# A change to a kernel

A Trainium2 kernel in raw Bass. Each change is traced through the code before it is run; then its result is given, and at the end why.

## The inputs

From the reference program:

~~~python
D_MODEL = 1024
BATCH = 1
SEQ = 512
DEPTH = 1
MEM_LEN = 256
POOL_WINDOWS = (2, 4, 8, 16)
POOL_GROUPS = 4
POOL_GROUP_DIM = D_MODEL // 8
POOL_DIM = POOL_GROUPS * POOL_GROUP_DIM
MLA_HEADS = 8
QK_NOPE_DIM = 128
QK_ROPE_DIM = 64
V_HEAD_DIM = 128
Q_LORA_RANK = 384
KV_LORA_RANK = 256
MLA_V_DIM = MLA_HEADS * V_HEAD_DIM
ROPE_THETA = 10000.0
Q_BLOCK = 128
XATTN_HEADS = 4
XATTN_HEAD_DIM = 128
XATTN_DIM = XATTN_HEADS * XATTN_HEAD_DIM
N_BRANCHES = 3
IN_SPLIT_SIZES = (POOL_DIM, Q_LORA_RANK, KV_LORA_RANK, QK_ROPE_DIM, XATTN_DIM, N_BRANCHES * D_MODEL)
D_IN = sum(IN_SPLIT_SIZES)
N_GROUPS = 4
EXPERTS_PER_GROUP = 8
N_EXPERTS = N_GROUPS * EXPERTS_PER_GROUP
TOP_K = 2
D_EXPERT = D_MODEL // 4
MOE_BLOCK = 128
RMS_EPS = 1e-6
NEG_INF = -1e30
DEPTH_2 = 2
HEAD_DIM = 64
A_Q_HEADS = 8
A_KV_HEADS = 2
WINDOW = 128
B_HEADS = 8
WIN_ROWS = 8
WIN_COLS = 16
QCOLS = 16
KCOLS = QCOLS + WIN_COLS
C_Q_HEADS = 8
C_KV_HEADS = 2
A_Q = A_Q_HEADS * HEAD_DIM
BRANCH_WIDTH = A_Q
def setup_inputs(seed=0):
    out = dict(first_inputs(seed))
    for name, value in second_inputs(seed + 1).items():
        if name != "x":
            out[name + "_2"] = value
    return out
def setup_inputs(seed=0):
    import zlib
    import numpy as np
    out = dict(_drawn_inputs(seed))
    spreads = {}
    factors = {'gate_b': 3.481,
     'q_norm_g': 3.494,
     'mem_norm_g': 3.924,
     'b_router_group': 5.914,
     'b_router_expert': 4.364,
     'ffn1_norm_2': 4.73,
     'mix_norm_2': 8.0,
     'sink_a_2': 8.0,
     'rpb_b_2': 6.037,
     'qnorm_c_2': 8.0,
     'knorm_c_2': 8.0,
     'ffn2_norm_2': 4.974,
     'final_norm_2': 2.728}
    for name, (base, spread) in spreads.items():
        noise = np.random.default_rng([zlib.crc32(name.encode()), seed]).standard_normal(out[name].shape)
        drawn = base * np.exp(spread * noise) if base else spread * noise
        out[name] = __import__('jax').numpy.asarray(drawn.astype(out[name].dtype))
    for name, factor in factors.items():
        out[name] = (out[name] * factor).astype(out[name].dtype)
    return out
~~~

## The kernel

This version passes the check below. Parts that the changes do not touch are left out, as marked.

~~~python
import math
from contextlib import ExitStack, contextmanager
import numpy as np
import concourse.bass as bass
from concourse import mybir
F32 = mybir.dt.float32
F32R = mybir.dt.float32r
I32 = mybir.dt.int32
ALU = mybir.AluOpType
ACT = mybir.ActivationFunctionType
AX = mybir.AxisListType
P = 128
# ... lines 13 to 18 left out
HALF = L // 2
# ... lines 20 to 22 left out
NEG = -1e30
# ... lines 24 to 29 left out
GATE, UP, DOWN = "gate", "up", "down"
PLAN = []
# ... lines 32 to 35 left out
PAIRS = len(PLAN)
UNIT_PAIRS = N_FF // 2
CHAINED = 1
BLOCK = QUAD * P
ORDER = [k + QUAD * high for k in range(QUAD) for high in range(2)]
def deep_of(number):
    kind, g, _ = PLAN[number % PAIRS]
    return GROUPS[g] // 2 if kind == DOWN else QUAD
def unit_pair_of(number):
    _, g, j = PLAN[number % PAIRS]
    return UNIT_PAIRS * (number // PAIRS) + sum(GROUPS[:g]) // 2 + j
# ... lines 47 to 58 left out
BRANCH_CHUNKS = 4
# ... lines 60 to 88 left out
class Tally:
# ... lines 90 to 112 left out
    def loop(self, eng, times, first=0, **per):
        per = {(("acc", int(k[3:])) if k.startswith("acc") else k): v for k, v in per.items()}
        assert per["panel"] % 2 == 0, "a loop's body takes panels from both slots alike"
        before = dict(self.n)
# ... lines 117 to 156 left out
        self.opens, self.closes, self.to, self.sink = opens, closes, to, sink
class Product:
    def __init__(self, bank, opens, acts, low):
        self.bank, self.opens, self.acts, self.low = bank, opens, acts, low
EDGE, W_BANK, V_BANK, Q_BANK, EDGE_ODD = range(5)
# ... lines 162 to 164 left out
A11, S1, S2, A12, S3, S4, A22 = range(7)
RAW = {A11: 0, A12: 2, A22: 3}
C11, C22, C12, C21 = range(4)
# ... lines 168 to 173 left out
        self.table, self.sink, self.opens, self.closes, self.to, self.late = table, sink, opens, closes, to, late
# ... lines 175 to 188 left out
def build(nc, mem, x, meta, positions, tables, g1, g2, tab, w8, wp, wexp, y, rows_in, rows_out):
# ... lines 190 to 192 left out
    def sem(name):
        return ctx.enter_context(nc.semaphore(name))
    with ctx:
        X = sb("X", [P, DC, L])
        at = nc.sbuf_base
        h_hi = sb("h_hi", [P, DC, L], F32R)
        e_h_hi = nc.alloc_sbuf_tensor_at("e_h_hi", [P, 2 * W_COLS], F32, offset=at)
        at = nc.sbuf_base
        h_lo = sb("h_lo", [P, DC, L], F32R)
        e_h_lo = nc.alloc_sbuf_tensor_at("e_h_lo", [P, 2 * W_COLS], F32, offset=at)
        at = nc.sbuf_base
# ... lines 204 to 207 left out
        at = nc.sbuf_base
# ... lines 209 to 212 left out
        at = nc.sbuf_base
# ... lines 214 to 217 left out
        at = nc.sbuf_base
# ... lines 219 to 222 left out
        at = nc.sbuf_base
        w_hi = sb("w_hi", [P, 2, PANEL * P], F32R)
        e_w_hi = nc.alloc_sbuf_tensor_at("e_w_hi", [P, W_COLS], F32, offset=at)
        at = nc.sbuf_base
# ... lines 227 to 229 left out
        at = nc.sbuf_base
# ... lines 231 to 236 left out
        at = nc.sbuf_base
# ... lines 238 to 241 left out
        at = nc.sbuf_base
# ... lines 243 to 246 left out
        at = nc.sbuf_base
# ... lines 248 to 250 left out
        at = nc.sbuf_base
# ... lines 252 to 266 left out
        ps = ctx.enter_context(nc.psum_tensor("ps", [P, 2 * N_ACC, BANK], F32))
# ... lines 268 to 271 left out
        n_route = COLUMNS["before"][0] + P - route_at
# ... lines 273 to 326 left out
        t_one = sem("t_one")
# ... lines 328 to 333 left out
        pair_hi = sem("pair_hi")
        pair_lo_pool = sem("pair_lo_pool")
        pair_lo_dve = sem("pair_lo_dve")
        s_one = sem("s_one")
        s_two = sem("s_two")
        s_three = sem("s_three")
        s_four = sem("s_four")
        product_done = sem("product_done")
        w_begun = sem("w_begun")
        fifth_kept = sem("fifth_kept")
# ... lines 344 to 349 stand in the diff
        v_scaled = sem("v_scaled")
        b_ready = sem("b_ready")
        picked_used = sem("picked_used")
        v_ready = sem("v_ready")
        v_hi = sem("v_hi")
        x_squared = sem("x_squared")
        x_hi = sem("x_hi")
        root_inverse = sem("root_inverse")
# ... lines 358 to 395 left out
        def grouped_pairs(kind, meta=True):
# ... lines 397 to 399 left out
            for j in range(4):
                for i in range(4):
# ... lines 402 to 406 left out
                    elif i < 2:
# ... lines 408 to 410 left out
                    pairs.append(Pair(
# ... lines 412 to 415 left out
                        sink=(lambda h, j=j: 4 * h + j) if windowed else None, opens=i == 0, closes=i == 3, to=j,
                        late=j == 3, turns=turns))
# ... lines 418 to 470 left out
        inverse = kb[:, 0, :]
# ... lines 472 to 507 left out
        def stretch(tile, at, n=E_COLS):
# ... lines 509 to 549 left out
        def chained(number):
            return number % PAIRS < PAIRS - 1 or number // PAIRS == CHAINED
        def opening(number):
            return number == 0 or not chained(number - 1)
# ... lines 554 to 574 left out
        def v_halves(m, first=False):
            src = e_h_hi if first else flat(merged[:, 1:5, :])
            return src[:, 0:8 * m].rearrange("p (a c) -> p a c", c=m)
        def v_staged(m):
            return staged[:, 0:8 * m].rearrange("p (a c) -> p a c", c=m)
# ... lines 580 to 593 left out
        fifth_product = s_all[:, 2 * L + BLOCK:2 * L + BLOCK + HALF]
        def bank_of(number, bank):
            return EDGE_ODD if bank == EDGE and number % 2 else bank
        def corner_at(number, one, m):
            return ps[:, bank_of(number, CORNER[one][2]), 0:m]
        def silu_at(one, m):
            row, half = CORNER[one][0:2]
            return s_all[:, HALF * (2 * row + half):HALF * (2 * row + half) + m]
# ... lines 602 to 606 left out
        def _(pe):
# ... lines 608 to 802 left out
            def merge(n, o_at, deep, written=None, at=0):
                chunks = 2 * BRANCH_CHUNKS if deep else BRANCH_CHUNKS
# ... lines 805 to 1054 left out
            def unit_pair(number, n, first, behind):
# ... lines 1056 to 1059 left out
                late = kind == DOWN and j == 0
                made = 3 * (units_ready(number) - 1)
                for i, one in enumerate(PRODUCTS):
# ... lines 1063 to 1078 left out
                    if i == S3:
                        pe.wait_ge(q_begun, number + 1)
                    if i == A22:
                        pe.wait_ge(v_added, number + 1)
                    if first and i in (A11, S2, A12):
                        pe.wait_ge(b_ready, 3 * QUAD * step + {A11: 10, S2: 11, A12: 12}[i])
# ... lines 1085 to 1105 left out
                    if late:
                        pe.wait_ge(hid_ready, made + {A11: 1, S1: 1, S2: 2, A12: 3, S3: 2, S4: 3, A22: 3}[i])
# ... lines 1108 to 1110 left out
                    ins.then_inc(product_done, 1)
# ... lines 1112 to 1124 left out
            def mixer(n, at, taken):
# ... lines 1126 to 1128 left out
                for kind in "abc":
# ... lines 1130 to 1145 left out
                    else:
# ... lines 1147 to 1165 left out
                        if kind == "a":
                            pe.wait_ge(corner_taken, taken)
# ... lines 1168 to 1195 left out
            pe.wait_ge(corner_taken, 4 * 4 * PAIRS)
            norm_sum(SEQ)
        @block.scalar
        def _(act):
            T = Tally()
            def split(m, count, width=PANEL):
                slot = m % 2
                act.wait_ge(raw_in[slot], 16 * count + 16)
                act.activation(w_hi[:, slot, 0:width * P], raw[:, slot, 0:width * P], ACT.Copy).then_inc(hi_done, 1)
# ... lines 1205 to 1215 left out
            def norm(n, n_squares=0, src=None, of=D, to_h=False, to=None):
# ... lines 1217 to 1222 left out
                if to_h:
                    for c in range(DC):
                        act.wait_ge(normed_chunk, T.next("normed"))
                        act.activation(h_hi[:, c, 0:n], t32[:, 2 * (c % 2), 0:n], ACT.Copy).then_inc(normed_hi, 1)
            def attention(steps, kind, base=0):
# ... lines 1228 to 1240 left out
                def turned(t):
# ... lines 1242 to 1246 left out
                    act.activation(pT[:, t % 2, 0:n, 0:s.M], out, ACT.Copy).then_inc(acc_free[ACC_T], 1)
                def high_out(s):
                    b, k = full(ACC_O)
                    T.next("o_hi")
                    act.activation(hid_hi[out_chunk(kind, base, s)], ps[:, 2 * ACC_O + s.to:2 * ACC_O + s.to + 1, :],
                                   ACT.Copy).then_inc(out_hi_done, 1)
# ... lines 1253 to 1260 left out
            def paired_attention(pairs, shape):
# ... lines 1262 to 1268 left out
                def keep(t):
# ... lines 1270 to 1274 left out
                    act.activation(out, src, ACT.Copy).then_inc(p_copied[1], 1)
                def keep_inverse(t):
                    if pairs[t].to == "meta":
                        full(ACC_T)
                        n, src = pairs[t].M, ps[:, 2 * ACC_T + 1, 3 * P:3 * P + pairs[t].M]
                        act.activation(meta_spread(n), src, ACT.Copy).then_inc(p_spread, 1)
                    else:
                        full(ACC_O)
                        act.activation(spread[:, 0:BANK], ps[:, 2 * ACC_O + 1, :], ACT.Copy).then_inc(p_spread, 1)
# ... lines 1284 to 1328 left out
            for c in range(DC):
# ... lines 1330 to 1333 left out
                act.activation(h_hi[:, c, 0:SEQ], t32[:, 2 * (c % 2), 0:SEQ], ACT.Copy).then_inc(normed_hi, 1)
# ... lines 1335 to 1340 left out
            for c in range(DC):
                act.wait_ge(normed_chunk, T.next("normed"))
                act.activation(hid4_hi[:, MEM * c:MEM * (c + 1)], t32[:, 2 * (c % 2), 0:MEM], ACT.Copy).then_inc(normed_hi, 1)
# ... lines 1344 to 1385 left out
            for d in range(DC):
# ... lines 1387 to 1392 left out
                act.activation(h_hi[:, d, 0:SEQ], t32[:, 2 * (d % 2), 0:SEQ], ACT.Copy).then_inc(normed_hi, 1)
            b, k = full()
            T.next("panel")
            act.activation(logits_turned, ps[0:N_GROUPS + EXPERTS, 2 * b, :], ACT.Copy).then_inc(acc_free[b], 1)
# ... lines 1397 to 1400 left out
            for t in range(4):
# ... lines 1402 to 1407 left out
                act.activation(h_rows[t], acc_flat(t), ACT.Copy, scale=token_root[:, t:t + 1]).then_inc(acc_free[t], 1)
# ... lines 1409 to 1411 left out
            def keep_rows(s):
# ... lines 1413 to 1415 left out
                act.activation(y_rows[s % 2], acc_flat(2), ACT.Copy).then_inc(y_row, 1)
            def silu_of(n):
# ... lines 1418 to 1420 left out
                act.activation(e_act[n % 2], ps[:, 2 + n % 2, 0:2 * P], ACT.Silu).then_inc(silu_done, 1)
            for m in range(OVERFLOW // 2):
# ... lines 1423 to 1431 left out
                act.activation(o_act, ps[:, 7, 0:2 * P], ACT.Silu).then_inc(o_silu, 1)
# ... lines 1433 to 1436 left out
            for t in range(4):
                first = picked[0][t]
                act.wait_ge(picked_in[t], 32)
                act.activation(first, first, ACT.Copy, scale=share[:, t:t + 1]).then_inc(weighed, 1)
            def sum_root(n=L, b=None):
                b, k = full(b)
                act.activation(as_acc(t32[:, 1, 0:n], n), acc(b, n), ACT.Sqrt, scale=1.0 / D).then_inc(acc_free[b], 1)
            def pair_high(number, i):
                if i == A11:
                    act.wait_ge(pair_in[number % 2], 16 * (1 + number % 2) * (number // 2 + 1))
                elif i not in RAW:
                    act.wait_ge({S1: s_one, S2: s_two, S3: s_three, S4: s_four}[i], number + 1)
                if number:
# ... lines 1450 to 1455 stand in the diff
                act.wait_ge(s_four, number)
                act.activation(s_bank(number, S2), pair_raw(number, RAW[A11]), ACT.Copy).then_inc(first_copied, 1)
            def hidden_high(number, part, m):
                u, (v, count) = unit_pair_of(number), VARIANTS[part]
                if part == 0:
                    act.wait_ge(t_one, u + 1)
                    if in_tail(number):
                        act.wait_ge(product_done, 7 * (number + 1))
                else:
                    act.wait_ge(t_rest, 2 * u + part)
                act.activation(hidden(number, PLAN[number % PAIRS][2], v, count, m, False), flat(v_staged(m)[:, v + (v > 0):v + (v > 0) + count, :]),
                               ACT.Copy).then_inc(hid_hi_done, 1)
            def operand_high(k, m, v, at, count):
                act.wait_ge(v_ready, T.next("v"))
                first = at + (at > 0)
                act.activation(fast_hi[:, k, at * m:(at + count) * m], flat(v[:, first:first + count, :]), ACT.Copy).then_inc(v_hi, 1)
# ... lines 1472 to 1477 left out
            def operand_chunk(step, d, gain, n, v):
# ... lines 1479 to 1483 left out
                act.activation(flat(v[:, 6:8, :] if high else v[:, 1:3, :]), x, ACT.Copy,
# ... lines 1485 to 1493 left out
                operand_chunk(step, d, gain, n, v_halves(n // 2))
            def mixer_chunk(d, gain, n):
                x = X[:, d, L - n:L]
                act.activation(hid_hi[:, d, 0:n], x, ACT.Copy, scale=gain[0][:, gain[1] + d:gain[1] + d + 1]).then_inc(x_hi, 1)
                act.activation(chunk_squares(d, n), x, ACT.Square).then_inc(x_squared, 1)
            def last_chunk(d, n):
                act.activation(chunk_squares(d, n), X[:, d, L - n:L], ACT.Square).then_inc(x_squared, 1)
# ... lines 1501 to 1507 stand in the diff
                    for one, d in ((C12, 0), (C21, 1)):
                        act.wait_ge(corner_taken, 4 * number + one + 1)
                        chunk(2 * PLAN[number % PAIRS][2] + d)
                for i, (kind, g, j) in enumerate(PLAN):
                    number = PAIRS * step + i
                    first, more = i == 0, chained(number)
                    before = PLAN[i - 1][0] if i else None
# ... lines 1515 to 1566 stand in the diff
                        for one in range(2):
                            split(T.n["panel"] + one, (T.n["panel"] + one) // 2)
                    if i == PAIRS - 1:
                        chunks(number)
                        if more:
                            pair_high(number + 1, A22)
                T.turn = 3
            def mixer(layer, n, at):
                meta = n == L
                for kind in "abc":
# ... lines 1577 to 1579 left out
                    if kind == "b":
                        with T.loop(act, 2, **(PAIRED_LOOP if meta else CLOSING_LOOP)) as g:
                            for c in range(2):
# ... lines 1583 to 1591 left out
                                act.activation(vb_flat[:, P * FIRST_TILE:P * (FIRST_TILE + 8)], acc_flat(b), ACT.Copy).then_inc(acc_free[b], 1)
                                paired_attention(blocked_pairs(meta), BLOCKED_B)
                    else:
# ... lines 1595 to 1608 left out
                        def swap(c, b=None):
                            m, first = (n, at) if c else (L, 0)
                            src = t32[:, c % 3, first:L] if b is None else acc(b, m)
                            for to in range(4):
                                rows_to, rows_from = slice(32 * to, 32 * to + 32), slice(32 * (to ^ 1), 32 * (to ^ 1) + 32)
                                out = swapped_at[rows_to, c, first:L]
                                act.activation(out if b is None else as_acc(out, m), src[rows_from], ACT.Copy).then_inc(swapped, 1)
# ... lines 1616 to 1648 left out
            def first_operand(c):
# ... lines 1650 to 1652 left out
                act.activation(out[:, META:L], X[:, c, META:L], ACT.Copy, scale=joint_gain[:, c:c + 1]).then_inc(v_scaled, 1)
# ... lines 1654 to 1692 left out
        def _(ve):
# ... lines 1694 to 1700 left out
            def settle():
                ve.drain()
            def rows(ap, n):
                return as_acc(ap, n)
            def two_parts(hi, lo, value, signal):
                ve.tensor_scalar(hi, value, 1.0, None, ALU.mult)
                settle()
                ve.tensor_tensor(lo, value, hi.bitcast(F32), ALU.subtract).then_inc(signal, 1)
# ... lines 1709 to 1759 left out
            def scaled(out, use=None, n=L, at=0):
                b, k = use or full()
                ve.tensor_tensor(rows(out, n), acc(b, n), rows(inverse[:, at:at + n], n), ALU.mult).then_inc(acc_free[b], 1)
# ... lines 1763 to 1791 left out
            def attention(steps, kind, base=0):
# ... lines 1793 to 1822 left out
                def finish(s):
# ... lines 1824 to 1827 left out
                    ve.tensor_tensor(hid_lo[at], src, hid_hi[at].bitcast(F32), ALU.subtract).then_inc(acc_free[ACC_O], 1)
# ... lines 1829 to 2127 left out
            def h_parts(n):
                def lo_part(c, use):
                    ve.wait_ge(normed_hi, use)
                    ve.tensor_tensor(h_lo[:, c, 0:n], t32[:, 2 * (c % 2), 0:n], h_hi[:, c, 0:n].bitcast(F32),
                                     ALU.subtract).then_inc(h_ready, 1)
# ... lines 2133 to 2153 left out
            def parts_of(n, src, gain, hi, lo, in_):
                def lo_part(c):
                    ve.wait_ge(normed_hi, uses[c])
                    ve.tensor_tensor(lo(c), t32[:, 2 * (c % 2), 0:n], hi(c).bitcast(F32), ALU.subtract).then_inc(h_ready, 1)
# ... lines 2158 to 2294 left out
            def h_low(d):
                ve.wait_ge(normed_hi, uses[d])
                ve.tensor_tensor(h_lo[:, d, 0:SEQ], t32[:, 2 * (d % 2), 0:SEQ], h_hi[:, d, 0:SEQ].bitcast(F32),
                                 ALU.subtract).then_inc(h_ready, 1)
# ... lines 2299 to 2351 left out
            def pair_sum(number, i):
                if i == S3:
                    if opening(number):
                        ve.wait_ge(pair_in[number % 2], 16 * (1 + number % 2) * (number // 2 + 1))
                        first = pair_raw(number, 0)
                    else:
                        ve.wait_ge(first_copied, copies(number))
                        first = s_bank(number, S2)
                    ve.tensor_tensor(s_bank(number, S3), first, pair_raw(number, 1), ALU.subtract).then_inc(s_three, 1)
                elif i == S2 and not opening(number):
                    settle()
                    ve.tensor_tensor(s_bank(number, S2), pair_raw(number, RAW[A22]), s_bank(number, S3), ALU.subtract).then_inc(s_two, 1)
                elif i == S2:
                    ve.wait_ge(s_one, number + 1)
                    ve.tensor_tensor(s_bank(number, S2), s_one_at(number), pair_raw(number, 0), ALU.subtract).then_inc(s_two, 1)
                else:
                    settle()
                    ve.tensor_tensor(s_bank(number, S4), pair_raw(number, 2), s_bank(number, S2), ALU.subtract).then_inc(s_four, 1)
            def pair_low(number, i):
                ve.wait_ge(pair_hi, 7 * number + i + 1)
                ve.tensor_tensor(lo_at(number, i), s_bank(number, i), hi_at(number, i).bitcast(F32), ALU.subtract).then_inc(pair_lo_dve, 1)
            def hidden_low(number, part, m):
                (v, count), k = VARIANTS[part], PLAN[number % PAIRS][2]
                ve.wait_ge(hid_hi_done, 3 * unit_pair_of(number) + part + 1)
                ve.tensor_tensor(hidden(number, k, v, count, m, True), flat(v_staged(m)[:, v + (v > 0):v + (v > 0) + count, :]),
                                 hidden(number, k, v, count, m, False).bitcast(F32), ALU.subtract).then_inc(hid_ready, 1)
            def operand_low(k, m, v, at, count):
                ve.wait_ge(v_hi, T.next("v"))
                cols, first = slice(at * m, (at + count) * m), at + (at > 0)
                ve.tensor_tensor(fast_lo[:, k, cols], flat(v[:, first:first + count, :]), fast_hi[:, k, cols].bitcast(F32),
                                 ALU.subtract).then_inc(b_ready, 1)
            def operand_parts(k, high, m, v, between=None):
                if high:
                    ve.tensor_tensor(v[:, 3:5, :], v[:, 7:8, :].to_broadcast([P, 2, m]), v[:, 0:3:2, :],
                                     ALU.subtract).then_inc(v_ready, 1)
                    settle()
                    ve.tensor_tensor(v[:, 5, :], v[:, 6, :], v[:, 3, :], ALU.subtract).then_inc(v_ready, 1)
                else:
                    ve.tensor_tensor(v[:, 0, :], v[:, 2, :], v[:, 1, :], ALU.subtract).then_inc(v_ready, 1)
                if between is not None:
# ... lines 2392 to 2404 left out
                k, high = divmod(d, 2)
                ve.wait_ge(v_scaled, T.next("v_scaled"))
                operand_parts(k, high, n // 2, v, lambda: add_squares(d, n))
            def mixer_chunk(d, gain, n):
                ve.wait_ge(x_hi, T.next("x_hi"))
                ve.scalar_tensor_tensor(hid_lo[:, d, 0:n], X[:, d, L - n:L], p_of(gain, d), hid_hi[:, d, 0:n].bitcast(F32),
                                        ALU.mult, ALU.subtract).then_inc(h_ready, 1)
                add_squares(d, n)
# ... lines 2413 to 2451 stand in the diff
                        for d in chunks_of(number):
# ... lines 2453 to 2510 stand in the diff
                ve.tensor_scalar(sinks[:, 0:10], p2[:, G2["sink"]:G2["sink"] + 10], -1.0, None, ALU.mult)
                ve.tensor_scalar(sinks[:, 10:11], p2[:, G2["qn"]:G2["qn"] + 1], 64 ** -0.5, None, ALU.mult)
                ve.tensor_scalar(sinks[:, 11:12], p2[:, G2["qn_other"]:G2["qn_other"] + 1], 64 ** -0.5, None, ALU.mult)
                settle()
                def blocks_first(ap):
                    return ap.rearrange("p (r b c) -> p b r c", b=4, c=WIN_COLS)
                for kind in "abc":
                    if kind == "b":
                        with T.loop(ve, 2, **(PAIRED_LOOP if meta else CLOSING_LOOP)) as g:
                            for c in range(2):
# ... lines 2521 to 2529 left out
                                ve.scalar_tensor_tensor(rows(q_raw[:, at:L], n), acc(b, n), 64 ** -0.5, rows(inverse[:, at:L], n),
# ... lines 2531 to 2539 left out
                                ve.tensor_tensor(rows(kb[:, 1, :], L), acc(b, L), rows(inverse, L), ALU.mult)
                                for at_tail in range(8, 8 + 3 * META, META):
                                    tail = ve.tensor_tensor(keys_tail[:, at_tail:at_tail + META], ps[:, 2 * b, 0:META],
                                                            inverse[:, 0:META], ALU.mult)
# ... lines 2544 to 2548 left out
                                def chunk(to, c=c, g=g):
                                    cols, count = (slice(0, META), META) if to == "meta" else (slice(META, L), BANK)
                                    return (slice(None), bass.ds(g * 2 + (O4 + c), 1), cols), weighted[:, :, 0:count]
                                paired_attention(blocked_pairs(meta), BLOCKED_B, chunk)
# ... lines 2553 to 2561 left out
                    def projected(c):
                        m, to = (n, at) if c else (L, 0)
                        b, k = full()
                        ve.tensor_tensor(rows(t32[:, c % 3, to:L], m), acc(b, m), rows(inverse[:, to:L], m), ALU.mult).then_inc(raw_q, 1)
# ... lines 2566 to 2633 left out
                    def chunks(to):
                        if to == "meta":
                            return ((slice(None), slice(O4, O4 + 4), slice(0, META)),
                                    weighted[:, 0, 0:4 * META].rearrange("p (a c) -> p a c", c=META))
                        return (slice(None), slice(O4 + to, O4 + to + 1), slice(META, L)), weighted[:, :, 0:BANK]
# ... lines 2639 to 2682 left out
            for k in range(QUAD):
# ... lines 2684 to 2695 left out
                if k == 2:
                    pair_sum(0, S2)
                    pair_sum(0, S3)
            pair_low(0, S2)
            pair_sum(0, S4)
            pair_low(0, S3)
            pair_low(0, S4)
# ... lines 2703 to 2711 left out
            for layer in range(LAYERS):
# ... lines 2713 to 2718 left out
                mixer(n, at, PAIRS * (2 * layer + 1))
                ffn(2 * layer + 1, n,
                    (lambda d: add_squares(d, n)) if closing else (lambda d: operand_chunk(d, n, v_staged(n // 2))))
# ... lines 2722 to 2725 left out
        def _(pool):
            T = Tally()
            pool.sem_inc(lo_done, 2)
            def low_part(width):
# ... lines 2730 to 2732 left out
                for cols in (slice(0, width // 2 * P), slice(width // 2 * P, width * P)):
                    ins = pool.tensor_tensor(w_lo[:, slot, cols], raw[:, slot, cols], w_hi[:, slot, cols].bitcast(F32), ALU.subtract)
# ... lines 2735 to 2739 left out
            def sum_one(number):
                pool.wait_ge(pair_in[number % 2], 16 * (1 + number % 2) * (number // 2 + 1))
                if number:
                    if opening(number - 1):
                        pool.wait_ge(s_two, number)
                    pool.wait_ge(pair_lo_pool, 4 * (number - 1) + 2)
                else:
                    pool.wait_ge(picked_used, 1)
                pool.tensor_tensor(s_one_at(number), pair_raw(number, 1), pair_raw(number, 3), ALU.add).then_inc(s_one, 1)
            def pair_lows(number, which):
                for i in which:
                    pool.wait_ge(pair_hi, 7 * number + i + 1)
                    if i == S1:
                        pool.wait_ge(s_one, number + 1)
                    if i == A22:
                        pool.wait_ge(s_four, number + 1)
                        pool.wait_ge(s_three, number + 1)
                    src = s_one_at(number) if i == S1 else pair_raw(number, RAW[i])
                    pool.tensor_tensor(lo_at(number, i), src, hi_at(number, i).bitcast(F32), ALU.subtract).then_inc(pair_lo_pool, 1)
            def variants(number, m):
                u, v = unit_pair_of(number), v_staged(m)
                pool.wait_ge(t_one, u + 1)
                pool.tensor_tensor(v[:, 3:5, :], v[:, 7:8, :].to_broadcast([P, 2, m]), v[:, 0:3:2, :], ALU.subtract).then_inc(t_rest, 1)
                pool.wait_ge(corner_taken, 4 * number + C21 + 1)
# ... lines 2764 to 2776 stand in the diff
                    low_part(width)
            several(BEHIND_MLA)
            low_part(POOL_W)
            several(LAST_OF_1)
            low_part(ROUTER_W)
            w_table = wexp.rearrange("e p n -> (e p) n")
            def x_gather(s, step):
                if s > 1:
# ... lines 2785 to 2787 left out
            def w_gather(m, i):
                if i:
                    pool.wait_ge(o_used, 2 * m + i)
                elif m:
# ... lines 2792 to 2826 left out
            sum_one(0)
            pair_work(0, HALF)
            for step in range(2 * LAYERS):
                number = PAIRS * step
                m = SEQ // 2 if step == 2 * LAYERS - 1 else HALF
                for i in range(PAIRS):
                    if chained(number):
                        pair_work(number + 1, m)
                    number += 1
                if step % 2 == 0:
# ... lines 2837 to 2839 left out
                    for d in range(DC):
                        if d < DC - 2:
                            low_part(PANEL)
                        if d == 1:
                            sum_one(number)
                        if d == 2:
                            pair_lows(number, (A11, S1))
                        if d == 4:
                            sum_one(number + 1)
                            pair_lows(number, (A12, A22))
        @block.sync
        def _(sp):
            T = Tally()
            for half in range(2):
                chunks = slice(DC // 2 * half, DC // 2 * (half + 1))
                sp.dma_start(X[:, chunks, META:L], x[:, chunks, :]).then_inc(x_in[half], 16)
# ... lines 2856 to 2943 left out
    at = 0
# ... lines 2945 to 2950 left out
def constant_tables():
    t = np.zeros((P, N_COLUMNS), np.float32)
    def put(name, a):
        at, n = COLUMNS[name]
# ... lines 2955 to 2979 left out
    after = np.where(p[None, :] <= p[:, None], 0, NEG)
    put("causal", np.concatenate([np.zeros((P, SEQ - P)), after], axis=1))
    before = np.where(p[None, :] >= p[:, None], 0, NEG)
# ... lines 2983 to 3050 left out
        for kind, g, j in PLAN:
# ... lines 3052 to 3064 left out
        def two_heads(at, j, within=np.arange(64)):
# ... lines 3066 to 3068 left out
        at = {"a": 0, "b": 768, "c": 2304}
        gates = 3072
        for n, kind in enumerate("abc"):
# ... lines 3072 to 3092 left out
        both = np.concatenate([a["w_gate_e"][0][e], a["w_up_e"][0][e]], axis=1)
# ... lines 3094 to 3111 left out
        at = np.where(seen, (2 * WIN_COLS - 1) * (key_row - row + 7) + off, 15 * (2 * WIN_COLS - 1))
        at = np.broadcast_to(at, (8, WIN_COLS, 8, KEY_COLS)).reshape(P, BLOCK_KEYS)
# ... lines 3114 to 3152 left out
~~~

## The check

Each version is built for the chip and then run in the instruction-level simulator with its race detector on. The run must end, and the outputs must be finite and agree with the reference within bounds. A version can fail by a data race, a semaphore race, a deadlock, NaN or inf, wrong values, a read of memory that it has not written, or a refusal by the build. The simulator fills memory that was never written with NaN and refuses most reads of bytes that still belong to an earlier tile. The race detector takes semaphore waits and drains, with what follows from them, as order. Queue order serves between TensorE's matmuls and transposes, except in the row-tile case below; on another engine it does not order a compute instruction's write after an earlier compute instruction's read, whatever the distance. It also counts as data races, when nothing orders them, two engines on one PSUM bank and 32-partition quadrant, reads included; two matmuls from different row tiles of one tiling mode into one bank and quadrant; and two Pool instructions in which different Q7 cores both read or both write the same 16 partitions, the cores being counted from each operand's start partition. A wait on an engine's compute instruction covers its earlier compute instructions. Most reads of SBUF or PSUM bytes last written under another tensor's name are refused, padding included.

## Change 1, to the kernel above

~~~diff
--- before.py
+++ after.py
@@ -344,6 +344,7 @@
         q_begun = sem("q_begun")
         v_added = sem("v_added")
         corner_scaled = sem("corner_scaled")
+        corner_acted = sem("corner_acted")
         corner_taken = sem("corner_taken")
         norm_full = sem("norm_full")
         root_ready = sem("root_ready")
@@ -1450,6 +1451,16 @@
                     act.wait_ge(product_done, 7 * (number - 1) + i + 1)
                 src = s_one_at(number) if i == S1 else pair_raw(number, RAW[i]) if i in RAW else s_bank(number, i)
                 act.activation(hi_at(number, i), src, ACT.Copy).then_inc(pair_hi, 1)
+            def edge_copied(number, m):
+                act.wait_ge(product_done, 7 * number + A11 + 1)
+                if number:
+                    act.wait_ge(corner_taken, 4 * (number - 1) + C11 + 1)
+                act.activation(ps[:, W_BANK, 0:m], ps[:, bank_of(number, EDGE), 0:m], ACT.Copy).then_inc(w_begun, 1)
+            def fifth_copied(number, m):
+                act.wait_ge(product_done, 7 * number + S1 + 1)
+                if number:
+                    act.wait_ge(v_added, number)
+                act.activation(fifth_product[:, 0:m], ps[:, V_BANK, 0:m], ACT.Copy).then_inc(fifth_kept, 1)
             def first_copy(number):
                 act.wait_ge(pair_in[number % 2], 16 * (1 + number % 2) * (number // 2 + 1))
                 act.wait_ge(pair_lo_dve, 3 * (number - 1) + 1)
@@ -1501,7 +1512,7 @@
             def corner(number, one, m):
                 act.wait_ge(corner_scaled, 4 * unit_pair_of(number) + one + 1)
                 at = corner_at(number, one, m)
-                act.activation(silu_at(one, m), at, ACT.Silu).then_inc(corner_taken, 1)
+                act.activation(at, at, ACT.Silu).then_inc(corner_acted, 1)
             def ffn(step, n=L, chunk=None, load_layer=None):
                 m = n // 2
                 def chunks(number):
@@ -1515,52 +1526,48 @@
                     closes = g == len(GROUPS) - 1 and kind == DOWN
                     late = before == UP and kind == DOWN
                     if late:
+                        first_copy(number + 1)
                         hidden_high(number - 1, 0, m)
-                    act.wait_ge(product_done, 7 * number + A11 + 1)
-                    if number:
-                        act.wait_ge(corner_taken, 4 * (number - 1) + C11 + 1)
-                    act.activation(ps[:, W_BANK, 0:m], ps[:, bank_of(number, EDGE), 0:m], ACT.Copy).then_inc(w_begun, 1)
+                        hidden_high(number - 1, 1, m)
+                    edge_copied(number, m)
                     if first:
                         act.wait_ge(norm_full, step + 1)
                         src = ps[:, Q_BANK:Q_BANK + 2, 0:HALF] if n == L else ps[:, Q_BANK, 0:n]
                         act.activation(as_acc(inverse[:, 0:n], n), src, ACT.Sqrt, scale=1.0 / D).then_inc(root_ready, 1)
                         if load_layer is not None:
                             act.dma_start(p2[:, :], g2[load_layer, :, :]).then_inc(layer_in, 16)
+                    if late:
+                        hidden_high(number - 1, 2, m)
+                    elif more:
+                        first_copy(number + 1)
+                    if i:
+                        pair_high(number, A22)
+                    if before == UP and not late:
+                        hidden_high(number - 1, 0, m)
+                    fifth_copied(number, m)
                     if more:
-                        first_copy(number + 1)
-                    if late:
-                        hidden_high(number - 1, 1, m)
-                        hidden_high(number - 1, 2, m)
+                        pair_high(number + 1, A11)
                     if before == GATE:
                         corner(number - 1, C21, m)
-                    if closes and j:
-                        chunks(number - 1)
-                    if i:
-                        pair_high(number, A22)
-                    if more:
-                        pair_high(number + 1, A11)
-                    act.wait_ge(product_done, 7 * number + S1 + 1)
-                    if number:
-                        act.wait_ge(v_added, number)
-                    act.activation(fifth_product[:, 0:m], ps[:, V_BANK, 0:m], ACT.Copy).then_inc(fifth_kept, 1)
-                    if before == UP and not late:
-                        hidden_high(number - 1, 0, m)
                     if more:
                         pair_high(number + 1, S1)
                         pair_high(number + 1, S2)
-                    if before == UP and not late:
-                        hidden_high(number - 1, 1, m)
+                    if closes and j:
+                        chunks(number - 1)
                     if kind == GATE:
                         corner(number, C11, m)
                     if more:
                         pair_high(number + 1, A12)
+                    if before == UP and not late:
+                        hidden_high(number - 1, 1, m)
                     if kind == GATE:
                         corner(number, C22, m)
                     if more:
                         pair_high(number + 1, S3)
-                        pair_high(number + 1, S4)
                     if before == UP and not late:
                         hidden_high(number - 1, 2, m)
+                    if more:
+                        pair_high(number + 1, S4)
                     if kind == GATE:
                         corner(number, C12, m)
                     if closes and j == 2 and step % 2 == 0:
@@ -2413,39 +2420,39 @@
             def corner_begun(number, one, m):
                 row, half, _, behind = CORNER[one]
                 kind = PLAN[number % PAIRS][0]
-                if one == C11 and number % PAIRS and PLAN[number % PAIRS - 1][0] == GATE:
-                    ve.wait_ge(corner_taken, 4 * number)
                 ve.wait_ge(product_done, 7 * number + behind + 1)
                 at = corner_at(number, one, m)
                 if kind == GATE:
                     ve.tensor_tensor(at, at, inverse[:, half * m:(half + 1) * m], ALU.mult).then_inc(corner_scaled, 1)
                 elif kind == UP:
                     ve.tensor_tensor(staged_at(one, m), at, silu_at(one, m), ALU.mult).then_inc(corner_taken, 1)
-                    if one == C12:
-                        v = v_staged(m)
-                        settle()
-                        ve.tensor_tensor(v[:, 0, :], v[:, 2, :], v[:, 1, :], ALU.subtract).then_inc(t_one, 1)
                 else:
-                    corner_rooted(number, one, m)
-                    settle()
                     x = X[:, chunks_of(number)[row], L - 2 * m + half * m:L - 2 * m + (half + 1) * m]
                     ve.scalar_tensor_tensor(x, at, 0.5, x, ALU.mult, ALU.add).then_inc(corner_taken, 1)
-            def corner_rooted(number, one, m):
+            def corner_kept(number, one, m):
                 half = CORNER[one][1]
-                at = corner_at(number, one, m)
-                ve.tensor_tensor(at, at, inverse[:, half * m:(half + 1) * m], ALU.mult)
+                ve.wait_ge(corner_acted, 4 * unit_pair_of(number) + one + 1)
+                ve.tensor_tensor(silu_at(one, m), corner_at(number, one, m), inverse[:, half * m:(half + 1) * m], ALU.mult)\
+                  .then_inc(corner_taken, 1)
+            def first_variant(m):
+                v = v_staged(m)
+                settle()
+                ve.tensor_tensor(v[:, 0, :], v[:, 2, :], v[:, 1, :], ALU.subtract).then_inc(t_one, 1)
+            def quarter_begun(number, m):
+                ve.wait_ge(product_done, 7 * number + S2 + 1)
+                ve.wait_ge(fifth_kept, number + 1)
+                ve.tensor_tensor(ps[:, Q_BANK, 0:m], ps[:, bank_of(number, EDGE), 0:m], fifth_product[:, 0:m], ALU.add).then_inc(q_begun, 1)
+            def fifth_added(number, m):
+                ve.wait_ge(product_done, 7 * number + S3 + 1)
+                ve.tensor_tensor(ps[:, V_BANK, 0:m], ps[:, bank_of(number, EDGE), 0:m], fifth_product[:, 0:m], ALU.add).then_inc(v_added, 1)
             def ffn(step, n, chunk):
                 m = n // 2
-                def chunks(number):
-                    settle()
-                    for d in range(2):
-                        chunk(2 * PLAN[number % PAIRS][2] + d)
                 for i, (kind, g, j) in enumerate(PLAN):
                     number = PAIRS * step + i
                     first, more = i == 0, chained(number)
                     before = PLAN[i - 1][0] if i else None
+                    late = before == UP and kind == DOWN
                     closes = g == len(GROUPS) - 1 and kind == DOWN
-                    edge, v_at = ps[:, bank_of(number, EDGE), 0:m], ps[:, V_BANK, 0:m]
                     if kind == DOWN and step == 0 and g == 0:
                         if j == 0:
                             invert_final()
@@ -2453,58 +2460,67 @@
                             scale_final(d)
                     if closes and j == 0:
                         ve.memset(merged[:, 0, :], EPS * D / P)
-                    if before is not None:
+                    if before == GATE:
+                        corner_kept(number - 1, C12, m)
+                    if i:
                         corner_begun(number - 1, C21, m)
-                    late = before == UP and kind == DOWN
                     if late:
                         hidden_low(number - 1, 0, m)
-                    settle()
+                        hidden_low(number - 1, 1, m)
                     if more:
+                        settle()
                         pair_sum(number + 1, S3)
-                        pair_sum(number + 1, S2)
                     if late:
-                        hidden_low(number - 1, 1, m)
                         hidden_low(number - 1, 2, m)
-                    if closes and j:
-                        chunks(number - 1)
                     if first:
                         ve.wait_ge(root_ready, step + 1)
-                    ve.wait_ge(product_done, 7 * number + S2 + 1)
-                    ve.wait_ge(fifth_kept, number + 1)
-                    settle()
-                    ve.tensor_tensor(ps[:, Q_BANK, 0:m], edge, fifth_product[:, 0:m], ALU.add).then_inc(q_begun, 1)
+                    quarter_begun(number, m)
                     if first:
                         ve.reciprocal(inverse[:, 0:m], inverse[:, 0:m])
+                    if more:
+                        pair_sum(number + 1, S2)
+                    if before == GATE:
+                        corner_kept(number - 1, C21, m)
+                    if before == UP and not late:
+                        hidden_low(number - 1, 0, m)
+                    if closes and j:
                         settle()
-                    else:
-                        if more:
-                            pair_low(number + 1, S2)
-                            pair_sum(number + 1, S4)
-                        corner_begun(number, C11, m)
-                        if before == UP and not late:
-                            hidden_low(number - 1, 0, m)
-                    ve.wait_ge(product_done, 7 * number + S3 + 1)
-                    ve.tensor_tensor(v_at, edge, fifth_product[:, 0:m], ALU.add).then_inc(v_added, 1)
+                        chunk(2 * (j - 1))
+                    if more:
+                        pair_sum(number + 1, S4)
+                    settle()
                     if first:
+                        fifth_added(number, m)
                         corner_begun(number, C11, m)
                         ve.reciprocal(inverse[:, m:n], inverse[:, m:n])
+                    else:
+                        corner_begun(number, C11, m)
+                        fifth_added(number, m)
                     settle()
                     corner_begun(number, C22, m)
-                    if first:
+                    if more:
                         pair_low(number + 1, S2)
-                        pair_sum(number + 1, S4)
+                    if kind == GATE:
+                        corner_kept(number, C11, m)
+                    if closes and j:
+                        chunk(2 * (j - 1) + 1)
+                    if before == UP and not late:
+                        hidden_low(number - 1, 1, m)
+                    if kind == GATE:
+                        corner_kept(number, C22, m)
+                    corner_begun(number, C12, m)
+                    if kind == UP:
+                        first_variant(m)
                     if more:
                         pair_low(number + 1, S3)
-                    if before == UP and not late:
-                        hidden_low(number - 1, 1, m)
-                    corner_begun(number, C12, m)
-                    if more:
                         pair_low(number + 1, S4)
                     if before == UP and not late:
                         hidden_low(number - 1, 2, m)
                     if i == PAIRS - 1:
                         corner_begun(number, C21, m)
-                        chunks(number)
+                        settle()
+                        for d in range(2):
+                            chunk(2 * j + d)
                 T.turn = 3
             def mixer(n, at, number):
                 meta = n == L
@@ -2764,13 +2780,16 @@
                 pool.wait_ge(t_rest, 2 * u + 1)
                 pool.tensor_tensor(v[:, 5, :], v[:, 6, :], v[:, 3, :], ALU.subtract).then_inc(t_rest, 1)
             def pair_work(number, m):
-                pair_lows(number, (A11, S1))
-                if chained(number):
-                    sum_one(number + 1)
-                pair_lows(number, (A12,))
+                pair_lows(number, (A11, S1, A12))
                 if number % PAIRS and PLAN[number % PAIRS - 1][0] == UP:
+                    if chained(number):
+                        sum_one(number + 1)
                     variants(number - 1, m)
-                pair_lows(number, (A22,))
+                    pair_lows(number, (A22,))
+                else:
+                    if chained(number):
+                        sum_one(number + 1)
+                    pair_lows(number, (A22,))
             several(AHEAD_OF_MLA)
             with T.loop(pool, MLA_PAIRS, panel=4):
                 for width in (ROPE_W, QUERY_W, LATENT_W, LATENT_W):
~~~

### Trace

1. Hunks in order.
- Semaphores: adds `corner_acted`.
- ACT helpers: `edge_copied` (EDGE to W_BANK, `w_begun`) and `fifth_copied` (V_BANK to `fifth_product`, `fifth_kept`), bodies taken from the old inline lines.
- ACT `corner`: Silu is now in place in PSUM and increments `corner_acted`, no longer `corner_taken`.
- ACT `ffn`: reorders `first_copy`, `hidden_high`, `pair_high`, `chunks` and the corners.
- DVE helpers: drops the `corner_taken` wait at C11 and `corner_rooted`. Adds `corner_kept` (PSUM times `inverse` into `silu_at`, `corner_taken`), `first_variant`, `quarter_begun` (writes Q_BANK) and `fifth_added` (writes V_BANK).
- DVE `ffn`: reorders everything; the unconditional `settle()` before the pair sums moves under `if more:`, and the `settle()` just before the Q_BANK write is gone.
- Pool `pair_work`: A12's low part goes before `sum_one`, which precedes `variants`.

2. Arithmetic. Before, the hidden value was up_raw * silu(gate*inv), and DOWN multiplied by inv in `corner_rooted`. Now `corner_kept` stores silu(gate*inv)*inv, UP multiplies by it, and DOWN adds 0.5*at. The factor is per token column and DOWN acts per column, so the two forms agree. `inverse[:, 0:m]` is reciprocated before a `settle()` and the first C11 read. The second half is reciprocated before the `settle()` ahead of C22. Values stand.

3. Semaphore order. Do `corner_taken` targets still name the right event? For a GATE pair, DVE issues kept C11, kept C22, then in the next trip kept C12 and kept C21, the last before `corner_begun(number, C11)`. With C11=0, C22=1, C12=2, C21=3 the counts 4*number+1..4 come in order. UP and DOWN give C11, C22, C12, C21, all from DVE. `corner_acted` counts likewise from ACT. No count is shared between engines.

4. Deadlock, GATE after UP (number=2, say). ACT: edge copy, first_copy(3), pair_high(2,A22), hidden_high(1,0), fifth copy. `t_one` for pair 1 came in DVE's previous trip. DVE reaches quarter_begun after S3's sum and finds `fifth_kept`. Then it makes `s_two`, which ACT needs for pair_high(3,S2), after the fifth copy. Pool: lows A11, S1, A12 of pair 2 have their highs from ACT's trip 1; sum_one(3), then variants(1), which needs C21 of pair 1, taken at the head of DVE's trip 2. hidden_high(1,1) then has `t_rest`. No cycle appears.

5. Deadlock, late DOWN. ACT runs first_copy(number+1), hidden_high parts 0 and 1, then `edge_copied`. PE's A11 needs `made + 1`, supplied by hidden_low part 0, which needs only ACT part 0. Part 1 needs Pool's variants, behind sum_one(number+1), whose input slot belonged to number-1, whose raw readers are one trip back. Part 2 comes after `edge_copied`, and PE needs it only from A12. This closes on printed lines, except the DMA's own waits and some of PE's, which are left out.

6. silu buffers. DVE writes `silu_at(C12)` at the head of the next trip and `silu_at(C21)` after quarter_begun; the unconditional `settle()` before corner_begun(number, C11) covers both before UP reads them. The next GATE's kept C11 comes after another such `settle()`, which covers UP's last read (C21). In-place Silu follows `corner_scaled`, and DVE's re-read follows `corner_acted`. Both are ordered.

7. V_BANK. fifth_added(number) overwrites V_BANK; the previous C22 reader is in trip number-1, and the unconditional `settle()` before C11 stands between. Fine on DVE's side.

8. Q_BANK. Who reads it last before quarter_begun writes it? `quarter_begun` starts C12's sum and the S4 product completes it, so C12 is the corner in Q_BANK. The other corners agree: C11 in W_BANK (`edge_copied` waits for its taking), C22 in V_BANK, and C21 in EDGE, which alternates. The CORNER table itself is left out. The C12 reader of number-1 is DVE: `corner_kept(number - 1, C12, m)` for GATE, otherwise corner_begun(number-1, C12) at the end of trip number-1. A write after an earlier read on DVE needs a drain or a semaphore path.

9. Middle trips. After the C12 read, `if more:` `settle()` runs before quarter_begun. When number-1 is a GATE, number is not the last pair of its step, hence `more` is true. Every trip with number % PAIRS < PAIRS-1 is covered.

10. Last trip, i = PAIRS-1. `chained` returns true only for `number // PAIRS == CHAINED`, i.e. step 1. In step 0, number = PAIRS-1, `more` is False. DVE's sequence from the previous DOWN trip is: `settle()`, C11, fifth_added, `settle()`, C22, pair_low S2, chunk, then C12: `ve.scalar_tensor_tensor(x, at, 0.5, ...)` reading Q_BANK, pair_low S3, pair_low S4. In the last trip come corner_begun(number-1, C21), no `settle()`, no late part, not first, then `ps[:, Q_BANK, 0:m]` written by quarter_begun. There is no drain between read and write; before the change there were two.

11. Can a semaphore path replace the drain? quarter_begun waits `product_done` 7*number+3 and `fifth_kept` number+1.
- ACT up to fifth_copied waits `corner_taken` at 4*(number-1)+1 (C11 only) and `v_added` number; both increments precede the C12 read. pair_high(number, A22) waits for a product of number-1.
- PE up to S2 of number needs S2's low part, issued on DVE before C12, and V_BANK free, which is C22, count 4*(number-1)+2. Low parts of S3 and S4 follow C12 but serve products after S2.
- Pool's lows of A11 and S1 depend on ACT's highs and pool sums, not on C12.
- PE's lines 1085 to 1105 are left out; a wait there at count 3 or more before S2 would close it, but the printed bank use gives PE no need for one, since DVE makes Q.
DVE's own waits at C21, pair_low S3 and pair_low S4 hang on PE and ACT work that does not wait on the C12 read either. The Trainium skill's Vector engine page describes a start-to-start gap after each instruction but denies that it is a visibility fence; the check demands a drain or semaphore anyway.

12. The same trip repeats in steps 2 and 3. In step 1 `more` is true and the drain is present. The other drains of the last trip (`if closes and j: settle()`) stand after the Q write, too late.

13. Weighing. Values, semaphore counts and progress hold on the printed lines. The one fault is the unordered write of Q_BANK after DVE's own C12 read in the last pair of an unchained step, first met in step 0. It depends on program structure, not timing. Forecast: the race detector reports a data race; the remaining doubt is an unseen PE wait.

Verdict before the run: it fails with a data race (chance of passing: 11 in 100).

### Result

The version failed with a data race.

~~~text
PsumBankConflict: PSUM bank conflict (core 0): Activation READ(ps) and the earlier DVE READ(ps) both use PSUM bank 5, partitions 0-31, and nothing orders them: the earlier instruction is DVE instruction #803 and engine Activation is only synchronized with DVE instructions through #802.
Prior Instruction I-32750 : DVE TensorTensor out=[dt.float32@ps_set+3584:[[4096, 128], [1, 512]]] in=[dt.float32@cs_set:[[1056, 128], [1, 512]], dt.float32@ps_set+2560:[[4096, 128], [1, 512]]] op=AluOpType.subtract  update:S[s_four]++1
Current Instruction I-24990 : ACT Activation wait:S[product_done]>=3 out=[dt.float32r@front_hi_69_set+1024:[[1536, 128], [1, 512]]] in=[dt.float32@ps_set+2560:[[4096, 128], [1, 512]], 0, 1, 0] func=ActivationFunctionType.Copy  update:S[pair_hi]++1
~~~

## Trying a fix

The DVE instruction, #803, is the sum S4: it reads bank 5 (2560 / 512), writes bank 7 and increments `s_four`. The ACT Copy from bank 5 waits for `product_done` 3 = 7*0 + S2 + 1, so it is `pair_high(1, S2)`. It follows `s_two`, which precedes S4, so the two reads can overlap. Before the change `pair_low(number + 1, S2)`, with its `pair_hi` wait, stood ahead of the S4 sum; the change put `pair_sum(number + 1, S4)` first. The repair orders that sum after ACT's copy. The wait inside `pair_sum` keeps the new order. The S2 sum's read of S3's bank needs none: ACT waits for `s_two` before copying S3. Step 10 also names an undrained Q_BANK write when `more` is false; the `settle()` becomes unconditional.

~~~diff
--- before.py
+++ after.py
@@ -2374,4 +2374,5 @@
                 else:
                     settle()
+                    ve.wait_ge(pair_hi, 7 * number + S2 + 1)
                     ve.tensor_tensor(s_bank(number, S4), pair_raw(number, 2), s_bank(number, S2), ALU.subtract).then_inc(s_four, 1)
             def pair_low(number, i):
@@ -2468,6 +2469,6 @@
                         hidden_low(number - 1, 0, m)
                         hidden_low(number - 1, 1, m)
+                    settle()
                     if more:
-                        settle()
                         pair_sum(number + 1, S3)
                     if late:
~~~

The count 7 * number + S2 + 1 is reached only when ACT has copied S2, so the bank 5 reads are ordered. ACT needs `s_one`, `s_two`, product S2 and, after a GATE, the scaled C21, none of which waits on this S4 sum, so no cycle appears. The unconditional drain separates the C12 read from the Q_BANK write. The remaining risk is another fault that the early stop hid, likely in left-out waits around the reordered chunks or PE. Chance of passing: 77 in 100.

The patched version passed the check.

The run confirms that the patched version passes, though it was not run on a chip. The `pair_hi` wait cures the bank 5 conflict by restoring an order the change dropped. DVE's S4 sum, and what follows it in DVE's queue, now waits for ACT's S2 copy. For pair 0 the wait adds nothing, since `pair_low(0, S2)` already stands ahead. The unconditional `settle()` was not tested alone, so the Q_BANK race remains unproven.

## Why change 1 failed

The deciding rule is the check's: two engines on one PSUM bank and quadrant conflict, reads included. Before the change the `pair_hi` wait of the S2 low part, meant for the subtraction behind it, also protected the S4 sum. The Trainium skill's PSUM page measured ScalarE-read against VectorE-read raising `PSUM_COLLISION` with mostly wrong data, so on a chip the same error and wrong values are to be expected when the reads overlap.

The trace in hindsight. The outcome was reached by a wrong cause: the trace never tested the bank of S2 shared by ACT and DVE. Step 4 came closest, naming `s_two` for `pair_high(3,S2)` without asking what DVE reads next.
Step 13, "The one fault is the unordered write of Q_BANK": the reported fault is the S2 bank's two reads.
Step 10, "before the change there were two": there were six drains, in `corner_begun` for DOWN, before the pair sums, in `chunks`, in `add_squares` for each of its two chunks, and before the Q write.
The Q_BANK race stays unconfirmed (not run separately); the patched version restores the unconditional `settle()` and lacks it.
Steps 8 and 11 rested on the left-out CORNER table and PE waits; step 12's "steps 2 and 3" rested on the left-out LAYERS.

To carry over. When an operation that carries a wait is moved behind another operation on its engine, list which waits it carried, and check every PSUM bank that the overtaking operation reads or writes against the other engines' reads and writes, since even two unordered reads of one bank and quadrant conflict.
